# A change to a kernel

A Trainium2 kernel in Tile. Each change is traced through the code before it is run; then its result is given, and at the end why.

## The inputs

From the reference program:

~~~python
D_MODEL = 1024
BATCH = 1
SEQ = 4096
DEPTH = 1
HEAD_DIM = 64
SB_HEADS = 8
SW_HEADS = 8
SW_KV_HEADS = 2
SB_WIDTH = SB_HEADS * HEAD_DIM
SW_WIDTH = SW_HEADS * HEAD_DIM
SW_KV_WIDTH = SW_KV_HEADS * HEAD_DIM
MIX_WIDTH = SB_WIDTH + SW_WIDTH
WINDOW = 128
BLOCK = 128
RMS_EPS = 1e-6
NEG_INF = -1e30
IN_SPLIT_SIZES = (SB_WIDTH, SB_WIDTH, SB_WIDTH, SB_WIDTH, SW_WIDTH, SW_KV_WIDTH, SW_KV_WIDTH, SW_WIDTH)
IN_WIDTH = 4 * SB_WIDTH + 2 * SW_WIDTH + 2 * SW_KV_WIDTH
kernel_name = "hymba_stickbreak_swa_sink_adaln"
_drawn_inputs = setup_inputs
def setup_inputs(seed: int = 0) -> dict:
    key = jax.random.key(seed)
    ks = jax.random.split(key, 11)
    D = D_MODEL
    x = jax.random.normal(ks[0], (BATCH, SEQ, D), jnp.float32)
    c = jax.random.normal(ks[1], (BATCH, D), jnp.float32)
    w_ada = jax.random.normal(ks[2], (DEPTH, D, 3 * D), jnp.float32) * (0.5 * D ** -0.5)
    b_ada = jax.random.normal(ks[3], (DEPTH, 3 * D), jnp.float32) * 0.01
    norm_g = 1.0 + 0.01 * jax.random.normal(ks[4], (DEPTH, D), jnp.float32)
    w_in = jax.random.normal(ks[5], (DEPTH, D, IN_WIDTH), jnp.float32) * (D ** -0.5)
    sinks = jax.random.normal(ks[6], (DEPTH, SW_HEADS), jnp.float32) * 0.5
    w_out = jax.random.normal(ks[7], (DEPTH, MIX_WIDTH, D), jnp.float32) * (MIX_WIDTH ** -0.5)
    final_g = 1.0 + 0.01 * jax.random.normal(ks[8], (D,), jnp.float32)
    return {"x": x, "c": c, "w_ada": w_ada, "b_ada": b_ada, "norm_g": norm_g,
            "w_in": w_in, "sinks": sinks, "w_out": w_out, "final_g": final_g}
def setup_inputs(seed=0):
    import zlib
    import numpy as np
    out = dict(_drawn_inputs(seed))
    spreads = {}
    factors = {'b_ada': 8.0, 'norm_g': 8.0, 'sinks': 200.0, 'final_g': 200.0}
    for name, (base, spread) in spreads.items():
        noise = np.random.default_rng([zlib.crc32(name.encode()), seed]).standard_normal(out[name].shape)
        drawn = base * np.exp(spread * noise) if base else spread * noise
        out[name] = __import__('jax').numpy.asarray(drawn.astype(out[name].dtype))
    for name, factor in factors.items():
        out[name] = (out[name] * factor).astype(out[name].dtype)
    return out
~~~

## The kernel

This version passes the check below. Parts that the changes do not touch are left out, as marked.

~~~python
from contextlib import ExitStack
import concourse.bass as bass
import concourse.tile as tile
from concourse import mybir
from concourse._compat import with_exitstack
F32 = mybir.dt.float32
F16 = mybir.dt.float16
BF16 = mybir.dt.bfloat16
I32 = mybir.dt.int32
U8 = mybir.dt.uint8
AF = mybir.ActivationFunctionType
ALU = mybir.AluOpType
PSUM = bass.MemoryType.PSUM
DRAM = bass.MemoryType.DRAM
D = 1024
KD = D // 128
NCH = 26
VCH = (8, 9, 10, 11, 21)
SBQ, SBK, SBV, SBG, SWQ, SWK, SWV, SWG = 0, 4, 8, 12, 16, 20, 21, 22
T = 512
NB = T // 128
EPS = 1e-6
HS = 16.0
WS = 1024.0
PROJ = 1.0 / (HS * WS)
YS = 1.0 / 16.0
OUTS = 1.0 / (YS * WS)
NEG = -1e30
OORD = (4, 5, 6, 7, 0, 1, 2, 3)
TICK = 5200.0
LAG, LAG2, TAIL = 8000.0, 3000.0, 2500.0
PASSES = ((0, 0), (0, 1), (1, 0))
REACH = 64
class Ring:
    def __init__(self, pool, n):
        self.pool, self.n, self.at = pool, n, {}
    def tile(self, shape, dtype, tag=None, name=None):
        if tag is None:
            return self.pool.tile(shape, dtype, name=name)
        i = self.at.get(tag, 0)
        self.at[tag] = i + 1
        return self.pool.tile(shape, dtype, tag=f"{tag}{i % self.n}", name=name)
class Kern:
    def __init__(self, tc, x, c, w_ada, b_ada, norm_g, w_in, sinks, w_out, final_g, out):
        self.tc, self.nc = tc, tc.nc
        self.x, self.c, self.w_ada, self.b_ada, self.norm_g = x[0], c, w_ada[0], b_ada, norm_g
        self.w_in, self.sinks, self.w_out, self.final_g, self.out = w_in[0], sinks, w_out[0], final_g, out[0]
        self.S = self.x.shape[0]
        self.NS = self.S // T
        self.general = False
    def open_const(self, ctx):
        tc, nc = self.tc, self.nc
        p = ctx.enter_context(tc.tile_pool(name="const", bufs=1))
        self.const = p
        d = ctx.enter_context(tc.tile_pool(name="dram", bufs=1, space=DRAM))
        self.wsc = {i: d.tile([128, KD, 2, 128], F16, name=f"wsc{i}") for i in range(NCH) if i not in VCH}
        self.ident = p.tile([128, 128], F32, name="ident")
        self.wo = p.tile([128, KD, 2, D], F16, name="wo")
        self.wv = p.tile([128, KD, 2, 640], F16, name="wv")
        self.bias = p.tile([128, 256], BF16, name="bias")
        self.d1 = p.tile([128, 4, 128 + REACH], U8, name="d1")
        self.ones = p.tile([128, 1], F32, name="ones")
        self.arow = d.tile([1, D], F32, name="arow")
        self.srow = d.tile([1, D], F32, name="srow")
        self.a16 = p.tile([128, KD], F32, name="a16")
        self.s16 = p.tile([128, KD], F32, name="s16")
        self.sink = p.tile([128, 8], F32, name="sink")
        self.nsink = p.tile([128, 8], F32, name="nsink")
        self.mh = p.tile([128, 1], F32, name="mh")
        self.alive = p.tile([128, 4], F32, name="alive")
    def open_work(self, ctx, sfx, bufs):
        self.P = {}
        for nm, n in bufs.items():
            kw = dict(space=PSUM) if nm in ("mm", "z", "pv") else {}
            self.P[nm] = Ring(ctx.enter_context(self.tc.tile_pool(name=nm + sfx, bufs=1, **kw)), n)
    def f32t(self):
        return self.P["f"].tile([128, D], F32, tag="f", name="f")
    def mm(self):
        return self.P["mm"].tile([128, 512], F32, tag="mm", name="mm")
    def setup_small(self):
        nc = self.nc
        P = self.P
        rows = P["f"].tile([40, 128], F32, tag="f", name="rows")
# ... lines 84 to 94 left out
        col = self.const.tile([128, 40], F32, name="col")
        nc.vector.tensor_copy(col, ps[:, 0:40])
        cond = self.const.tile([128, KD], F32, name="cond")
        nc.scalar.activation(cond, col[:, 0:8], AF.Sigmoid)
        nc.vector.tensor_tensor(out=cond, in0=cond, in1=col[:, 0:8], op=ALU.mult)
        self.col, self.cond = col, cond
    def mod_part(self, which, k, st):
        nc = self.nc
        acc = self.acc0
        ck = self.cond[:, k:k + 1]
        if k == 0:
            nc.vector.tensor_scalar(out=acc, in0=st, scalar1=ck, scalar2=None, op0=ALU.mult)
        else:
            nc.vector.scalar_tensor_tensor(out=acc, in0=st, scalar=ck, in1=acc, op0=ALU.mult, op1=ALU.add)
    def mod_load(self, which, k, st):
        self.nc.sync.dma_start(out=st, in_=self.w_ada[k * 128:(k + 1) * 128, which * D:(which + 1) * D])
    def bc(self, name):
        return self.P["bc"].tile([128, D], F32, tag="bc", name=name)
    def mod_cols(self, which):
        nc = self.nc
        ps = self.P["pv"].tile([128, 512], F32, tag="pv", name="modps")
        for j in range(KD):
            nc.tensor.matmul(out=ps[:, j:j + 1], lhsT=self.acc0[:, j * 128:(j + 1) * 128], rhs=self.ones[:, 0:1],
                             start=True, stop=True)
        mod = self.const.tile([128, KD], F32, name=f"mod{which}")
        o = 16 + which * KD
        nc.vector.tensor_tensor(out=mod, in0=ps[:, 0:KD], in1=self.col[:, o:o + KD], op=ALU.add)
        return mod
    def setup_x0(self):
        nc = self.nc
        stage = self.wo.rearrange("p m e n -> p m (e n)").bitcast(F32)
# ... lines 126 to 129 left out
        xT = self.P["hT"].tile([128, KD, T], F32, tag="hT", name="xT")
        hT = self.new_hT(0)
# ... lines 132 to 134 left out
        for k in range(KD):
            self.mod_part(1, k, stage[:, k])
            self.mod_load(0, k, stage[:, k])
        for b in range(2, NB):
            self.x_norm(xs[b], hT[:, b, 0])
        self.run_later(9)
        scale = self.mod_cols(1)
        nc.vector.tensor_scalar(out=self.a16, in0=scale, scalar1=1.0, scalar2=HS, op0=ALU.add, op1=ALU.mult)
        nc.vector.tensor_tensor(out=self.a16, in0=self.a16, in1=self.col[:, 8:16], op=ALU.mult)
        for k in range(KD):
            ps = self.mm()
            for b in range(NB):
                nc.tensor.transpose(ps[:, b * 128:(b + 1) * 128], xs[b][:, k * 128:(k + 1) * 128], self.ident)
            nc.scalar.activation(xT[:, k, :], ps, AF.Identity, scale=self.a16[:, k:k + 1])
        self.stage_load()
        self.stage_load()
        self.stage_load()
        for k in range(KD):
            self.mod_part(0, k, stage[:, k])
        shift = self.mod_cols(0)
        self.stage_split()
        nc.vector.tensor_scalar(out=self.s16, in0=shift, scalar1=HS, scalar2=None, op0=ALU.mult)
        self.spare = xT
        for k in range(KD):
            xk = xT[:, k, :].rearrange("p (b t) -> p b t", t=128)
            nc.scalar.activation(hT[:, :, 0, k, :], xk, AF.Identity, bias=self.s16[:, k:k + 1])
            nc.vector.scalar_tensor_tensor(out=hT[:, :, 1, k, :], in0=xk, scalar=self.s16[:, k:k + 1],
                                           in1=hT[:, :, 0, k, :], op0=ALU.add, op1=ALU.subtract)
        for row, col in ((self.arow, self.a16), (self.srow, self.s16)):
            nc.sync.dma_start(out=row.rearrange("o (k p) -> p (o k)", p=128), in_=col)
    def new_hT(self, s):
        self.hT[s] = self.P["hT"].tile([128, NB, 2, KD, 128], F16, tag="hT", name="hT")
        return self.hT[s]
    def setup_masks(self):
        nc = self.nc
        nc.sync.dma_start(out=self.sink, in_=self.sinks.to_broadcast([128, 8]))
        nc.vector.tensor_scalar(out=self.nsink, in0=self.sink, scalar1=-1.0, scalar2=None, op0=ALU.mult)
        rel = self.P["nb"].tile([128, 256], F32, tag="nb", name="rel")
        nc.gpsimd.iota(rel, pattern=[[-1, 256]], base=128, channel_multiplier=1,
                       allow_small_or_imprecise_dtypes=True)
        nc.vector.tensor_scalar(out=self.bias, in0=rel, scalar1=-1.0, scalar2=None, op0=ALU.mult)
        nc.gpsimd.affine_select(out=self.bias, in_=self.bias, pattern=[[-1, 256]], compare_op=ALU.is_ge,
                                fill=NEG, base=128, channel_multiplier=1)
        nc.gpsimd.affine_select(out=self.bias, in_=self.bias, pattern=[[1, 256]], compare_op=ALU.is_ge,
                                fill=NEG, base=-1, channel_multiplier=-1)
        self.stick_ends(self.d1, REACH)
    def stick_ends(self, out, reach):
        nc = self.nc
        d1 = self.P["beta"].tile([128, 4, 128 + reach], F32, tag="beta", name="d1f")
        nc.gpsimd.memset(d1, 1.0)
        nc.gpsimd.affine_select(out=d1, in_=d1, pattern=[[0, 4], [1, 128 + reach]], compare_op=ALU.is_ge,
                                fill=0.0, base=-reach, channel_multiplier=-1)
        nc.vector.tensor_copy(out, d1)
    def setup_wo_items(self):
        nc = self.nc
        st, seen = {}, set()
        def load(i):
            if i >= 2 * KD or i in seen:
                return
            seen.add(i)
            t = st[i] = self.spare.rearrange("p (a b) t -> p a (b t)", b=2)[:, i % 4, :]
            if i < KD:
                self.mod_load(2, i, t)
            else:
                nc.sync.dma_start(out=t, in_=self.w_out[(i - KD) * 128:(i - KD + 1) * 128, :])
        def gates(i):
            self.mod_part(2, i, st.pop(i))
        def bcast():
            gb = st["gb"] = self.acc0
            for k in range(KD):
                sl = gb[:, k * 128:(k + 1) * 128]
                nc.vector.scalar_tensor_tensor(out=sl, in0=self.ident, scalar=self.col[:, 32 + k:33 + k], in1=sl,
                                               op0=ALU.mult, op1=ALU.add)
            ones = self.f32t()[:, 0:128]
            nc.vector.memset(ones, 1.0)
            self.later(5, lambda: spread(ones))
        def spread(ones):
            gb = st["gb"]
            pss = [self.mm(), self.mm()]
            for n in range(2):
                nc.tensor.matmul(out=pss[n], lhsT=ones, rhs=gb[:, n * 512:(n + 1) * 512], start=True, stop=True)
            for n in range(2):
                nc.vector.tensor_scalar(out=gb[:, n * 512:(n + 1) * 512], in0=pss[n], scalar1=WS, scalar2=None,
                                        op0=ALU.mult)
        def wo(i):
            t = st.pop(i)
            m = i - KD
            nc.vector.tensor_tensor(out=t, in0=t, in1=st["gb"], op=ALU.mult)
            self.later(2, lambda: halves(t, m))
        def halves(t, m):
            nc.scalar.activation(self.wo[:, m, 0, :], t, AF.Copy)
            nc.gpsimd.tensor_tensor(out=self.wo[:, m, 1, :], in0=t, in1=self.wo[:, m, 0, :], op=ALU.subtract)
        def first():
            for i in range(3):
                load(i)
        def step(i):
            load(i + 3 if i < KD else i + 2)
            gates(i) if i < KD else wo(i)
        out = [(0.0, first)] + [(0.0, lambda i=i: step(i)) for i in range(KD)] + [(0.0, bcast)]
        out += [(0.0, lambda: None)] * 3 + [(0.0, lambda i=i: step(i)) for i in range(KD, 2 * KD)]
        return out
    def stage_load(self):
        if self.spos[0] < len(self.sorder):
            c = self.sorder[self.spos[0]]
            self.spos[0] += 1
            st = self.f32t().rearrange("p (k n) -> p k n", n=128)
            self.nc.sync.dma_start(out=st, in_=self.w_in[:, c * 128:(c + 1) * 128].rearrange("(k p) n -> p k n", p=128))
            self.staged.append(st)
    def stage_split(self):
        nc = self.nc
        if self.spos[1] >= self.spos[0]:
            return
        c = self.sorder[self.spos[1]]
        self.spos[1] += 1
        st = self.staged.pop(0)
        if SBV <= c < SBV + 4:
            dst = self.wv[:, :, :, (c - SBV) * 128:(c - SBV + 1) * 128]
        elif c == SWV:
            dst = self.wv[:, :, :, 512:640]
        else:
            dst = self.wq[(0, c)] = self.P["w"].tile([128, KD, 2, 128], F16, tag="w", name="w")
        nc.scalar.activation(dst[:, :, 0, :], st, AF.Copy, scale=WS)
        nc.vector.scalar_tensor_tensor(out=dst[:, :, 1, :], in0=st, scalar=WS, in1=dst[:, :, 0, :],
                                       op0=ALU.mult, op1=ALU.subtract)
        if c not in VCH:
            self.later(4, lambda: nc.sync.dma_start(out=self.wsc[c][:], in_=dst))
    def w_prefetch(self, s, c):
        t = self.wq[(s, c)] = self.P["w"].tile([128, KD, 2, 128], F16, tag="w", name="w")
        self.nc.scalar.dma_start(out=t, in_=self.wsc[c][:])
    def load_fg(self):
        self.fg = self.bc("fg")
        self.nc.sync.dma_start(out=self.fg, in_=self.final_g.unsqueeze(0).to_broadcast([128, D]))
    def load_mod(self):
        self.ab, self.sb = self.bc("ab"), self.bc("sb")
        self.nc.sync.dma_start(out=self.ab, in_=self.arow.to_broadcast([128, D]))
        self.nc.sync.dma_start(out=self.sb, in_=self.srow.to_broadcast([128, D]))
    def rinv(self, ssq):
        nc = self.nc
        r = self.P["sm"].tile([128, 1], F32, tag="r", name="r")
        nc.gpsimd.tensor_scalar(out=r, in0=ssq, scalar1=1.0 / D, scalar2=EPS, op0=ALU.mult, op1=ALU.add)
        nc.gpsimd.tensor_tensor(out=r, in0=r, in1=self.mh, op=ALU.pow)
        return r
    def x_load(self, src):
        xt = self.f32t()
        self.nc.sync.dma_start(out=xt, in_=src)
        return xt
    def ssq(self, xt, junk):
        junk = junk.rearrange("p k t -> p (k t)").bitcast(BF16)
        ssq = self.P["sm"].tile([128, 1], F32, tag="ssq", name="ssq")
        self.nc.scalar.activation(junk, xt, AF.Square, accum_out=ssq)
        return self.rinv(ssq)
    def x_norm(self, xt, junk):
        r = self.ssq(xt, junk)
        self.later(2, lambda: self.nc.vector.tensor_scalar(out=xt, in0=xt, scalar1=r, scalar2=None, op0=ALU.mult))
    def later(self, n, fn):
        if self.general:
            fn()
        else:
            self.deferred.append([n, fn])
    def run_later(self, n=1):
        todo = self.deferred
        self.deferred = []
        for d in todo:
            d[0] -= n
            if d[0] <= 0:
                d[1]()
            else:
                self.deferred.append(d)
    def x_items(self, s, row0):
        nc = self.nc
        st = {}
        def load(b):
            if b == 0:
                self.load_mod()
            st[b] = self.x_load(self.x[bass.ds(row0 + b * 128, 128), :])
        def norm(b):
            xt = st[b]
            r = self.ssq(xt, self.hT[s][:, b, 0])
            self.later(2, lambda: modulate(xt, r))
        def modulate(xt, r):
            nc.vector.scalar_tensor_tensor(out=xt, in0=xt, scalar=r, in1=self.ab, op0=ALU.mult, op1=ALU.mult)
            nc.gpsimd.tensor_tensor(out=xt, in0=xt, in1=self.sb, op=ALU.add)
        def split(b):
            xt = st.pop(b)
            hl = self.P["hl"].tile([128, 2, D], F16, tag="hl", name="hl")
            nc.scalar.activation(hl[:, 0], xt, AF.Copy)
            nc.gpsimd.tensor_tensor(out=hl[:, 1], in0=xt, in1=hl[:, 0], op=ALU.subtract)
            self.later(5, lambda: transpose(b, hl))
        def transpose(b, hl):
            for e in range(2):
                nc.sync.dma_start_transpose(out=self.hT[s][:, b, e], in_=hl[:, e, :])
        return [[(0.0, lambda f=f, b=b: f(b)) for f in (load, norm, split)] for b in range(NB)]
    def chunk_items(self, s, c, evac):
        nc = self.nc
        st = {}
        items = []
        def part(k0):
            if k0 == 0:
                st["ps"] = self.mm()
                self.advance_w(s)
            elif k0 == 4 and s == 0 and self.spos[1] < 13:
                self.advance_w(s)
            w, hT, ps = self.wq[(s, c)], self.hT[s], st["ps"]
            for k in range(k0, k0 + 2):
                for i, (a, b) in enumerate(PASSES):
                    nc.tensor.matmul(out=ps, lhsT=w[:, k, a, :], rhs=hT[:, :, b, k, :],
                                     start=(k == 0 and i == 0), stop=(k == KD - 1 and i == 2))
            if k0 == KD - 2:
                evac(ps)
                del self.wq[(s, c)]
        for k0 in range(0, KD, 2):
            items.append((1300.0, lambda k0=k0: part(k0)))
        return items
    def split_heads(self, ps, dst, scale=(PROJ, PROJ)):
        nc = self.nc
        a, b = scale
        nc.scalar.activation(dst[0:64, 0], ps[0:64], AF.Copy, scale=a)
        nc.scalar.activation(dst[64:128, 1], ps[64:128], AF.Copy, scale=b)
        nc.vector.scalar_tensor_tensor(out=dst[64:128, 0], in0=ps[0:64], scalar=a, in1=dst[0:64, 0],
                                       op0=ALU.mult, op1=ALU.subtract)
        nc.vector.scalar_tensor_tensor(out=dst[0:64, 1], in0=ps[64:128], scalar=b, in1=dst[64:128, 1],
                                       op0=ALU.mult, op1=ALU.subtract)
    def evac_q(self, s, pair):
        def f(ps):
            nc = self.nc
            t = self.P["q"].tile([128, 2, 2, T], F16, tag="q", name="q")
            h = 2 * (pair - 4)
            self.split_heads(ps, t[:, 0], (PROJ, PROJ) if pair < 4 else (PROJ * 2.0 ** (h - 2), PROJ * 2.0 ** (h - 1)))
            self.later(1, lambda: turn(t))
            self.q[(s, pair)] = t
        def turn(t):
            for a, b in ((0, 64), (64, 0)):
                self.nc.scalar.dma_start(out=t[a:a + 64, 1], in_=t[b:b + 64, 0])
        return f
    def evac_k(self, s, pair, pool):
        def f(ps):
            t = self.P[pool].tile([128, 2, T], F16, tag=pool, name=pool)
            self.split_heads(ps, t)
            self.k[(s, pair)] = t
        return f
    def evac_g(self, s, pair):
        def f(ps):
            nc = self.nc
            t = self.P["gs"].tile([128, T], F32, tag="gs", name="gs")
            nc.scalar.activation(t, ps, AF.Sigmoid, scale=PROJ)
            nc.vector.scalar_tensor_tensor(out=t, in0=ps, scalar=PROJ * YS / WS, in1=t, op0=ALU.mult, op1=ALU.mult)
            self.g[(s, pair)] = t
        return f
    def v_items(self, s, blk0):
        nc = self.nc
        st = {}
        def evac(ps, tb, cols):
            if tb not in st:
                st[tb] = self.v[blk0 + tb] = self.P["v"].tile([128, 2, 640], F16, tag="v", name="v")
            else:
                self.vready.add(blk0 + tb)
            t = st[tb]
            nc.scalar.activation(t[:, 0, cols], ps, AF.Copy, scale=PROJ)
            nc.vector.scalar_tensor_tensor(out=t[:, 1, cols], in0=ps, scalar=PROJ, in1=t[:, 0, cols],
                                           op0=ALU.mult, op1=ALU.subtract)
        def part(tb, k0):
            if k0 == 0:
                st["ps"] = self.mm()
            hT, ps = self.hT[s], st["ps"]
            for k in range(k0, k0 + 2):
                for i, (b, a) in enumerate(PASSES):
                    nc.tensor.matmul(out=ps, lhsT=hT[:, tb, b, k, :], rhs=self.wv[:, k, a, 0:512],
                                     start=(k == 0 and i == 0), stop=(k == KD - 1 and i == 2))
            if k0 == KD - 2:
                evac(ps, tb, slice(0, 512))
        def shared(tb):
            hT = self.hT[s]
            if tb == 0:
                st["sw"] = self.mm()
            ps = st["sw"][:, tb * 128:(tb + 1) * 128]
            for k in range(KD):
                for i, (b, a) in enumerate(PASSES):
                    nc.tensor.matmul(out=ps, lhsT=hT[:, tb, b, k, :], rhs=self.wv[:, k, a, 512:640],
                                     start=(k == 0 and i == 0), stop=(k == KD - 1 and i == 2))
            if tb == NB - 1:
                for b in range(NB):
                    evac(st["sw"][:, b * 128:(b + 1) * 128], b, slice(512, 640))
        items = []
        for tb in range(NB):
            items.append([(1300.0, lambda tb=tb, k0=k0: part(tb, k0)) for k0 in range(0, KD, 2)])
        items.append([(1350.0, lambda tb=tb: shared(tb)) for tb in range(NB)])
        return items
    def att_s1(self, s, pair, g, st):
        nc = self.nc
        P = self.P
# ... lines 425 to 427 left out
        kp = self.kp[4 if sw else pair]
        z = P["z"].tile([128, 4, 256], F32, tag="z", name="z")
        k0 = 0 if sw or self.general else 128 - REACH
        W = 256 - k0
# ... lines 432 to 451 left out
        if not sw:
            nb = P["nb"].tile([128, 4, W], F32, tag="nb", name="nb")
            be = P["beta"].tile([128, 4, W], F32, tag="beta", name="beta")
# ... lines 455 to 471 left out
        else:
            sp = P["nb"].tile([128, 4, 256], F32, tag="nb", name="sp")
            p = P["beta"].tile([128, 4, 256], F32, tag="beta", name="p")
            nm = P["sm"].tile([128, 4], F32, tag="nm", name="nm")
            sm = P["sm"].tile([128, 4], F32, tag="smm", name="smm")
            es = P["sm"].tile([128, 4], F32, tag="es", name="es")
# ... lines 478 to 503 left out
    def split_w(self, st):
        nc = self.nc
        w, k0 = st["w32"], st["k0"]
        t = st["w"] = self.P["w16"].tile([128, 2, D], F16, tag="w16", name="w16")
        t4 = t.rearrange("p e (u n) -> p e u n", n=256)
        hi, lo = t4[:, 0, :, k0:256], t4[:, 1, :, k0:256]
        if k0:
            nc.gpsimd.memset(t4[:, :, :, 0:k0], 0.0)
        nc.scalar.activation(hi, w, AF.Copy, scale=WS)
        nc.vector.scalar_tensor_tensor(out=lo, in0=w, scalar=WS, in1=hi, op0=ALU.mult, op1=ALU.subtract)
    def att_s2(self, st):
        wT = st["wT"] = self.P["wT"].tile([128, 2, KD, 128], F16, tag="wT", name="wT")
        for e in range(2):
            self.nc.sync.dma_start_transpose(out=wT[:, e], in_=st["w"][:, e, :])
    def att_s3(self, s, pair, g, st, blk0):
        nc = self.nc
        sw = pair >= 4
        wT = st["wT"].rearrange("p e (h c) n -> p e h (c n)", h=2)
        pv = self.P["pv"].tile([128, 256], F32, tag="pv", name="pv")
# ... lines 523 to 531 left out
        cols = slice(g * 256, (g + 1) * 256)
        if self.general and not sw:
            nc.vector.tensor_copy(self.acc[:, pair, cols], pv)
            return
        self.gate(s, pair, g, pv)
    def gate(self, s, pair, g, pv):
        nc = self.nc
        if g == 0:
            self.yT[(s, pair)] = self.P["yT"].tile([128, 2, T], F16, tag="yT", name="yT")
        y = self.yT[(s, pair)]
        cols = slice(g * 256, (g + 1) * 256)
        y32 = self.g[(s, pair)][:, cols]
        nc.vector.tensor_tensor(out=y32, in0=pv, in1=y32, op=ALU.mult)
        nc.vector.tensor_copy(y[:, 0, cols], y32)
        nc.gpsimd.tensor_tensor(out=y[:, 1, cols], in0=y32, in1=y[:, 0, cols], op=ALU.subtract)
    def o_items(self, s, tb, row0):
        nc = self.nc
        st = {}
        items = []
        rows = bass.ds(row0 + tb * 128, 128)
        def norm(xt):
            if self.general or s + 2 >= self.NS:
                junk = self.hT[s if self.general else self.NS][:, tb, 0]
            else:
                junk = self.f32t().bitcast(F16)[:, 0:D].rearrange("p (k t) -> p k t", t=128)
            r = self.ssq(xt, junk)
            self.later(2, lambda: store(xt, r))
        def store(xt, r):
            nc.vector.scalar_tensor_tensor(out=xt, in0=xt, scalar=r, in1=self.fg, op0=ALU.mult, op1=ALU.mult)
            nc.sync.dma_start(out=self.out[rows, :], in_=xt)
        def part(n, ms):
            if n == 0 and ms[0] == OORD[0]:
                st["x"] = self.f32t()
                nc.sync.dma_start(out=st["x"], in_=self.x[rows, :])
            if ms[0] == OORD[0]:
                st[n] = self.mm()
            ps = st[n]
            for m in ms:
                y = self.yT[(s, m)]
                for i, (a, b) in enumerate(PASSES):
                    nc.tensor.matmul(out=ps, lhsT=y[:, a, tb * 128:(tb + 1) * 128],
                                     rhs=self.wo[:, m, b, n * 512:(n + 1) * 512],
                                     start=(m == OORD[0] and i == 0), stop=(m == OORD[-1] and i == 2))
            if ms[-1] == OORD[-1]:
                xt = st["x"]
                sl = slice(n * 512, (n + 1) * 512)
                nc.vector.scalar_tensor_tensor(out=xt[:, sl], in0=ps, scalar=OUTS, in1=xt[:, sl],
                                               op0=ALU.mult, op1=ALU.add)
# ... lines 580 to 582 left out
        for n in range(2):
            groups = [OORD[0:2], OORD[2:4], OORD[4:6], OORD[6:7], OORD[7:8]]
            items.append([(650.0 * len(ms), lambda n=n, ms=ms: part(n, ms)) for ms in groups])
        return items
    def o_block(self, s, tb, row0):
        return [it for half in self.o_items(s, tb, row0) for it in half]
    def advance_w(self, s):
        if s == 0 and self.spos[1] < len(self.sorder):
            self.stage_load()
            self.stage_split()
        elif s != "G" and self.wpos < len(self.worder):
            self.w_prefetch(*self.worder[self.wpos])
            self.wpos += 1
    def main(self):
        nc = self.nc
        NS = self.NS
        self.hT, self.q, self.k, self.g, self.v, self.yT, self.wq = {}, {}, {}, {}, {}, {}, {}
        self.kp = [self.P["kp"].tile([128, 2, 128], F16, name=f"kp{i}") for i in range(5)]
        order = [SWK, SWG, SWG + 1, SWG + 2, SWQ, SWQ + 1, SWG + 3, SWQ + 2, SWQ + 3]
        for p in range(4):
            order += [SBK + p, SBQ + p, SBG + p]
        self.worder = [(s, c) for s in range(1, NS) for c in order]
        self.sorder = [SWK, SWG, SWG + 1, SWG + 2, SBV, SWQ, SBV + 1, SWQ + 1, SBV + 2, SWG + 3, SBV + 3, SWV] + order[7:]
        self.spos, self.staged = [0, 0], []
        self.wpos = 0
        self.vready, self.deferred = {-1}, []
        self.acc0 = self.bc("acc0")
        self.setup_small()
        self.setup_masks()
        for i in range(5):
            nc.gpsimd.memset(self.kp[i], 0.0)
        v0 = self.P["v"].tile([128, 2, 640], F16, tag="v", name="v")
        nc.gpsimd.memset(v0, 0.0)
        self.v[-1] = v0
        self.setup_x0()
        self.stage_load()
        self.stage_split()
        fill = []
        ticks = []
        self.groups = []
        extra = self.setup_wo_items()
        beat = [0]
        def add(items, after=-1):
            for ns, f in items:
                fill.append((ns, f, after))
                beat[0] += 1
                if extra and beat[0] >= 4 and beat[0] % 5 in (0, 2):
                    fill.append((0.0, extra.pop(0)[1], -1))
        def pair_groups(s, pair):
            for g in range(2):
                self.groups.append((len(fill), s, pair, g))
        last_group = {}
        for s in range(NS):
            xi = self.x_items(s + 1, (s + 1) * T) if s + 1 < NS else []
            xat = {}
            when = ((2, 4, 6, 8), (3, 5, 7, 9), (4, 6, 8, 10)) if s else ((0, 2, 4, 6), (1, 3, 5, 7), (2, 4, 6, 8))
            for b, its in enumerate(xi):
                for i, it in enumerate(its):
                    xat.setdefault(when[i][b], []).append(it)
            unit = [0]
            def step(items, after=-1):
                add(items, after)
                if s:
                    add(xat.get(unit[0], []))
                unit[0] += 1
            if s:
                add([(0.0, lambda s=s: self.new_hT(s + 1))])
            step(self.chunk_items(s, SWK, self.evac_k(s, 4, "ksw")))
            for p in range(3):
                step(self.chunk_items(s, SWG + p, self.evac_g(s, 4 + p)))
            vi = self.v_items(s, s * NB)
            step(self.chunk_items(s, SWQ, self.evac_q(s, 4)))
            pair_groups(s, 4)
            nv = 5 if s else 3
            vo = [0, 1, 4, 2, 3]
            for i in vo[:nv]:
                step(vi[i])
            for p in range(1, 4):
                if p == 2:
                    add(self.chunk_items(s, SWG + 3, self.evac_g(s, 7)))
                step(self.chunk_items(s, SWQ + p, self.evac_q(s, 4 + p)))
                pair_groups(s, 4 + p)
                if s > 0 and p == 1:
                    add([(0.0, self.load_fg)])
                if s > 0:
                    add(self.o_block(s - 1, p - 1, (s - 1) * T), last_group[s - 1])
                elif p < 3:
                    add(vi[vo[2 + p]])
            if s > 0:
                add(self.o_block(s - 1, 3, (s - 1) * T), last_group[s - 1])
            for p in range(4):
                if s == 0 and p == 0:
                    assert not extra, len(extra)
                    add([(0.0, lambda: self.new_hT(1))])
                chunks = [self.chunk_items(s, SBK + p, self.evac_k(s, p, "ksb")),
                          self.chunk_items(s, SBQ + p, self.evac_q(s, p)),
                          self.chunk_items(s, SBG + p, self.evac_g(s, p))]
                for j, ch in enumerate(chunks):
                    for it in ch:
                        add([it])
                    if s == 0:
                        add(xat.get(3 * p + j, []))
                pair_groups(s, p)
            assert not extra
            last_group[s] = len(self.groups) - 1
        add([(0.0, self.load_fg)])
        for t0 in range(0, NB, 2):
            halves = [h for tb in (t0, t0 + 1) for h in self.o_items(NS - 1, tb, (NS - 1) * T)]
            for h in halves:
                add(h[:-1], len(self.groups) - 3)
            for h in halves:
                add(h[-1:], len(self.groups) - 2 + t0 // 2)
        G = self.groups
        state = [dict() for _ in G]
        nt = 2 * len(G) + 4
        done_s3 = [-1]
        def run_tick(t):
            g = t // 2
            if t % 2 == 0:
                if g < len(G):
                    _, s, p, gg = G[g]
                    self.att_s1(s, p, gg, state[g])
                return
            if g >= 2:
                _, s, p, gg = G[g - 2]
# ... lines 708 to 715 left out
        def ready(t, i):
            g = t // 2
            if t % 2 == 0:
                return g >= len(G) or G[g][0] <= i
            if g >= 2:
                _, s, p, gg = G[g - 2]
                return (s * NB + 2 * gg + 1) in self.vready
            return True
# ... lines 724 to 731 left out
        for i, (ns, f, after) in enumerate(fill):
# ... lines 733 to 746 left out
    def reach_flag(self):
        nc = self.nc
        m = self.P["sm"].tile([128, 1], F32, tag="ssq", name="am")
        nc.vector.tensor_reduce(out=m, in_=self.alive, op=ALU.max, axis=mybir.AxisListType.X)
        ps = self.P["pv"].tile([128, 512], F32, tag="pv", name="reach")
        nc.tensor.transpose(ps[0:1, 0:128], m, self.ident)
        nc.vector.tensor_reduce(out=m[0:1], in_=ps[0:1, 0:128], op=ALU.max, axis=mybir.AxisListType.X)
        self.flag = self.const.tile([1, 1], I32, name="flag")
        nc.vector.tensor_scalar(out=self.flag, in0=m[0:1], scalar1=0.0, scalar2=None, op0=ALU.is_gt)
    def older(self, qb, idx):
        nc = self.nc
        P = self.P
        kt = P["kv"].tile([128, 8, 128], F16, tag="ko", name="ko")
        vt = P["kv"].tile([128, 2, 512], F16, tag="vo", name="vo")
        nc.sync.dma_start(out=kt, in_=self.kd[bass.ds(idx, 1)].rearrange("o p h n -> (o p) h n"))
        nc.sync.dma_start(out=vt, in_=self.vd[bass.ds(idx, 1)].rearrange("o p j n -> (o p) j n"))
        z = P["z"].tile([128, 8, 128], F32, tag="z", name="zo")
        for h in range(8):
            for j in range(2):
                nc.tensor.matmul(out=z[:, h, :], lhsT=self.q[("G", h // 2)][:, j, h % 2, qb * 128:(qb + 1) * 128],
                                 rhs=kt[:, h, :], start=(j == 0), stop=(j == 1))
        st = {"w": P["w16"].tile([128, 2, D], F16, tag="w16", name="w16o")}
        for e in range(2):
            nb = P["nb"].tile([128, 4, 129], F32, tag="nb", name="nbo")
            be = P["beta"].tile([128, 4, 128], F32, tag="beta", name="beo")
            d1 = P["d1"].tile([128, 4, 129], F32, tag="d1", name="d1o")
# ... lines 773 to 784 left out
            w, t = be.rearrange("p u n -> p (u n)"), st["w"][:, :, 512 * e:512 * e + 512]
            nc.scalar.activation(t[:, 0], w, AF.Copy, scale=WS)
            nc.vector.scalar_tensor_tensor(out=t[:, 1], in0=w, scalar=WS, in1=t[:, 0], op0=ALU.mult, op1=ALU.subtract)
        self.att_s2(st)
        wT = st["wT"]
        pv = P["pv"].tile([128, 4, 128], F32, tag="pv", name="pvo")
        for p in range(4):
            for i, (a, b) in enumerate(PASSES):
                for h in range(2):
                    c = (2 * p + h) * 64
                    nc.tensor.matmul(out=pv[h * 64:(h + 1) * 64, p, :], lhsT=vt[:, a, c:c + 64],
                                     rhs=wT[:, b, 2 * p + h, :], start=(i == 0), stop=(i == 2), skip_group_check=True)
        acc = self.acc[:, :, qb * 128:(qb + 1) * 128]
        nc.vector.tensor_tensor(out=acc, in0=pv, in1=acc, op=ALU.add)
    def run_general(self, ctx):
        tc, nc = self.tc, self.nc
        NS = self.NS
        self.general = True
        self.open_work(ctx, "g", dict(f=3, hT=1, w=2, q=4, ksb=1, ksw=1, kp=1, v=4, nb=1, beta=1, w16=1, wT=1, gs=5,
                                      hl=1, bc=2, yT=8, sm=4, d1=1, kv=1, gp=1, mm=4, z=1, pv=2))
        dp = ctx.enter_context(tc.tile_pool(name="dramg", bufs=1, space=DRAM))
        nblk = NS * NB + 3
        self.kd = dp.tile([nblk, 128, 8, 128], F16, name="kd")
        self.vd = dp.tile([nblk, 128, 2, 512], F16, name="vd")
        gp = self.P["gp"]
        self.acc = gp.tile([128, 4, T], F32, name="acc")
        self.carry = gp.tile([128, NB, 8], F32, name="carry")
        self.bias0 = gp.tile([128, 256], BF16, name="bias0")
        self.d1 = gp.tile([128, 4, 256], U8, name="d1g")
        self.stick_ends(self.d1, 128)
        vprev = gp.tile([128, 2, 640], F16, name="vprev")
        self.kp = [self.P["kp"].tile([128, 2, 128], F16, name=f"kpg{i}") for i in range(5)]
        for t in self.kp + [vprev]:
            nc.vector.memset(t, 0.0)
        nc.vector.tensor_copy(self.bias0, self.bias)
        nc.vector.memset(self.bias0[:, 0:128], NEG)
        zero = self.P["f"].tile([128, 1024], F16, tag="f", name="zero")
# ... lines 822 to 825 left out
        def run(items):
            for _, f in items:
                f()
        with tc.For_i(0, NS, 1) as s:
            self.hT, self.q, self.k, self.g, self.v, self.yT, self.wq = {}, {}, {}, {}, {}, {}, {}
            row0 = s * T
            def chunk(c, evac):
                self.w_prefetch("G", c)
                run(self.chunk_items("G", c, evac))
            def attend(pair):
                for g in range(2):
                    st = {}
                    self.att_s1("G", pair, g, st)
                    self.split_w(st)
                    self.att_s2(st)
                    self.att_s3("G", pair, g, st, 0)
# ... lines 842 to 855 left out
            for p in range(4):
                chunk(SBK + p, self.evac_k("G", p, "ksb"))
                kt = self.k[("G", p)]
                for tb in range(NB):
                    nc.sync.dma_start(
                        out=self.kd[bass.ds(s * NB + (tb + 3), 1), :, 2 * p:2 * p + 2, :].rearrange(
                            "o p h n -> (o p) h n"),
                        in_=kt[:, :, tb * 128:(tb + 1) * 128])
                chunk(SBQ + p, self.evac_q("G", p))
                chunk(SBG + p, self.evac_g("G", p))
                attend(p)
            with tc.For_i(0, s * NB + 2, 1) as jj:
                for qb in range(NB):
                    idx = nc.s_assert_within(s * NB - jj + (qb + 1), 0, NS * NB + 2,
                                             skip_runtime_bounds_check_because="jj is at most s * NB + 1")
                    self.older(qb, idx)
            for p in range(4):
                for g in range(2):
                    self.gate("G", p, g, self.acc[:, p, g * 256:(g + 1) * 256])
            self.load_fg()
            for tb in range(NB):
                run(self.o_block("G", tb, row0))
            nc.vector.tensor_copy(vprev, self.v[NB - 1])
            nc.vector.tensor_copy(self.bias0, self.bias)
BUFS = dict(f=4, hT=2, w=3, q=2, ksb=2, ksw=1, kp=1, v=5, nb=1, beta=1, w16=1, wT=2, gs=4, hl=1, bc=2, yT=12, sm=2,
            mm=4, z=1, pv=2)
def finish(tc, kn):
    reach = tc.nc.values_load(kn.flag[0:1, 0:1], min_val=0, max_val=1)
    with tc.If(reach > 0):
        with ExitStack() as gctx:
            kn.run_general(gctx)
@with_exitstack
def body(ctx, tc, x, c, w_ada, b_ada, norm_g, w_in, sinks, w_out, final_g, out):
    kn = Kern(tc, x, c, w_ada, b_ada, norm_g, w_in, sinks, w_out, final_g, out)
    kn.open_const(ctx)
    with ExitStack() as wctx:
        kn.open_work(wctx, "", BUFS)
        with tc.manual_schedule():
            kn.main()
    finish(tc, kn)
_INS = ["x", "c", "w_ada", "b_ada", "norm_g", "w_in", "sinks", "w_out", "final_g"]
def kernel(**inputs):
    import numpy as _np
    import concourse.bacc as _bacc
    from concourse.bass_utils import run_bass_kernel_spmd as _run
    nc = _bacc.Bacc("TRN2", target_bir_lowering=False, num_devices=1)
    arrays, args = {}, []
    for name in _INS:
        a = _np.ascontiguousarray(inputs[name])
        arrays[f"in_{name}_dram"] = a
        args.append(nc.dram_tensor(f"in_{name}_dram", a.shape, mybir.dt.from_np(a.dtype), kind="ExternalInput").ap())
    args.append(nc.dram_tensor("out_0_dram", tuple(inputs["x"].shape), F32, kind="ExternalOutput").ap())
    with tile.TileContext(nc) as tc:
        body(tc, *args)
    r = _run(nc, [arrays], core_ids=[0])
    return r.results[0]["out_0_dram"]
~~~

## The check

Each version is built for the chip and then run in the instruction-level simulator with its race detector on. The run must end, and the outputs must be finite and agree with the reference within bounds. A version can fail by a data race, a semaphore race, a deadlock, NaN or inf, wrong values, a read of memory that it has not written, or a refusal by the build. The simulator fills memory that was never written with NaN and refuses most reads of bytes that still belong to an earlier tile. Tile gives a tile its slot at its first write; tiles of one tag take their slots in the order in which the code first writes them, while other ready work may be reordered; a deadlock over slots is found when the kernel is built.

## Change 1, to the kernel above

~~~diff
--- before.py
+++ after.py
@@ -154,7 +154,6 @@
         shift = self.mod_cols(0)
         self.stage_split()
         nc.vector.tensor_scalar(out=self.s16, in0=shift, scalar1=HS, scalar2=None, op0=ALU.mult)
-        self.spare = xT
         for k in range(KD):
             xk = xT[:, k, :].rearrange("p (b t) -> p b t", t=128)
             nc.scalar.activation(hT[:, :, 0, k, :], xk, AF.Identity, bias=self.s16[:, k:k + 1])
@@ -187,52 +186,45 @@
         nc.vector.tensor_copy(out, d1)
     def setup_wo_items(self):
         nc = self.nc
-        st, seen = {}, set()
-        def load(i):
-            if i >= 2 * KD or i in seen:
-                return
-            seen.add(i)
-            t = st[i] = self.spare.rearrange("p (a b) t -> p a (b t)", b=2)[:, i % 4, :]
-            if i < KD:
-                self.mod_load(2, i, t)
-            else:
-                nc.sync.dma_start(out=t, in_=self.w_out[(i - KD) * 128:(i - KD + 1) * 128, :])
-        def gates(i):
-            self.mod_part(2, i, st.pop(i))
+        pool = self.P["yT"].pool
+        half = lambda i, name: pool.tile([128, 512], F32, tag=f"yT{i}", name=name)
+        gb = [half(8 + n, "gb") for n in range(2)]
+        raw = self.wo.rearrange("p m e n -> p m (e n)").bitcast(F32)
+        st = {}
+        def gates(k):
+            ck = self.cond[:, k:k + 1]
+            for n in range(2):
+                t = raw[:, k, n * 512:(n + 1) * 512]
+                if k == 0:
+                    nc.vector.tensor_scalar(out=gb[n], in0=t, scalar1=ck, scalar2=None, op0=ALU.mult)
+                else:
+                    nc.vector.scalar_tensor_tensor(out=gb[n], in0=t, scalar=ck, in1=gb[n], op0=ALU.mult, op1=ALU.add)
+            self.later(4, lambda: nc.sync.dma_start(out=raw[:, k], in_=self.w_out[k * 128:(k + 1) * 128, :]))
         def bcast():
-            gb = st["gb"] = self.acc0
             for k in range(KD):
-                sl = gb[:, k * 128:(k + 1) * 128]
+                sl = gb[k // 4][:, (k % 4) * 128:(k % 4 + 1) * 128]
                 nc.vector.scalar_tensor_tensor(out=sl, in0=self.ident, scalar=self.col[:, 32 + k:33 + k], in1=sl,
                                                op0=ALU.mult, op1=ALU.add)
-            ones = self.f32t()[:, 0:128]
+            ones = st["ones"] = half(10, "onesq")[:, 0:128]
             nc.vector.memset(ones, 1.0)
-            self.later(5, lambda: spread(ones))
-        def spread(ones):
-            gb = st["gb"]
+        def spread():
             pss = [self.mm(), self.mm()]
             for n in range(2):
-                nc.tensor.matmul(out=pss[n], lhsT=ones, rhs=gb[:, n * 512:(n + 1) * 512], start=True, stop=True)
+                nc.tensor.matmul(out=pss[n], lhsT=st["ones"], rhs=gb[n], start=True, stop=True)
             for n in range(2):
-                nc.vector.tensor_scalar(out=gb[:, n * 512:(n + 1) * 512], in0=pss[n], scalar1=WS, scalar2=None,
-                                        op0=ALU.mult)
-        def wo(i):
-            t = st.pop(i)
-            m = i - KD
-            nc.vector.tensor_tensor(out=t, in0=t, in1=st["gb"], op=ALU.mult)
+                nc.vector.tensor_scalar(out=gb[n], in0=pss[n], scalar1=WS, scalar2=None, op0=ALU.mult)
+        def wo(m):
+            t = [half(10 + n, "wot") for n in range(2)]
+            for n in range(2):
+                nc.vector.tensor_tensor(out=t[n], in0=raw[:, m, n * 512:(n + 1) * 512], in1=gb[n], op=ALU.mult)
             self.later(2, lambda: halves(t, m))
         def halves(t, m):
-            nc.scalar.activation(self.wo[:, m, 0, :], t, AF.Copy)
-            nc.gpsimd.tensor_tensor(out=self.wo[:, m, 1, :], in0=t, in1=self.wo[:, m, 0, :], op=ALU.subtract)
-        def first():
-            for i in range(3):
-                load(i)
-        def step(i):
-            load(i + 3 if i < KD else i + 2)
-            gates(i) if i < KD else wo(i)
-        out = [(0.0, first)] + [(0.0, lambda i=i: step(i)) for i in range(KD)] + [(0.0, bcast)]
-        out += [(0.0, lambda: None)] * 3 + [(0.0, lambda i=i: step(i)) for i in range(KD, 2 * KD)]
-        return out
+            for n in range(2):
+                sl = slice(n * 512, (n + 1) * 512)
+                nc.scalar.activation(self.wo[:, m, 0, sl], t[n], AF.Copy)
+                nc.gpsimd.tensor_tensor(out=self.wo[:, m, 1, sl], in0=t[n], in1=self.wo[:, m, 0, sl], op=ALU.subtract)
+        return [lambda k=k: self.mod_load(2, k, raw[:, k]) for k in range(KD)] + \
+            [lambda k=k: gates(k) for k in range(KD)] + [bcast, spread] + [lambda m=m: wo(m) for m in range(KD)]
     def stage_load(self):
         if self.spos[0] < len(self.sorder):
             c = self.sorder[self.spos[0]]
@@ -315,15 +307,17 @@
             nc.vector.scalar_tensor_tensor(out=xt, in0=xt, scalar=r, in1=self.ab, op0=ALU.mult, op1=ALU.mult)
             nc.gpsimd.tensor_tensor(out=xt, in0=xt, in1=self.sb, op=ALU.add)
         def split(b):
-            xt = st.pop(b)
-            hl = self.P["hl"].tile([128, 2, D], F16, tag="hl", name="hl")
-            nc.scalar.activation(hl[:, 0], xt, AF.Copy)
-            nc.gpsimd.tensor_tensor(out=hl[:, 1], in0=xt, in1=hl[:, 0], op=ALU.subtract)
-            self.later(5, lambda: transpose(b, hl))
-        def transpose(b, hl):
+            xt = st[b]
+            hi = self.P["hi"].tile([128, D], F16, tag="hi", name="hi")
+            lo = xt.bitcast(F16)[:, 0:D]
+            nc.scalar.activation(hi, xt, AF.Copy)
+            nc.gpsimd.tensor_tensor(out=lo, in0=xt, in1=hi, op=ALU.subtract)
+            st[b] = (hi, lo)
+        def turn(b):
+            hl = st.pop(b)
             for e in range(2):
-                nc.sync.dma_start_transpose(out=self.hT[s][:, b, e], in_=hl[:, e, :])
-        return [[(0.0, lambda f=f, b=b: f(b)) for f in (load, norm, split)] for b in range(NB)]
+                nc.sync.dma_start_transpose(out=self.hT[s][:, b, e], in_=hl[e])
+        return [[(0.0, lambda f=f, b=b: f(b)) for f in (load, norm, split, turn)] for b in range(NB)]
     def chunk_items(self, s, c, evac):
         nc = self.nc
         st = {}
@@ -550,11 +544,8 @@
         items = []
         rows = bass.ds(row0 + tb * 128, 128)
         def norm(xt):
-            if self.general or s + 2 >= self.NS:
-                junk = self.hT[s if self.general else self.NS][:, tb, 0]
-            else:
-                junk = self.f32t().bitcast(F16)[:, 0:D].rearrange("p (k t) -> p k t", t=128)
-            r = self.ssq(xt, junk)
+            hi = self.P["hi"].tile([128, D], F16, tag="hi", name="junk")
+            r = self.ssq(xt, hi.rearrange("p (k t) -> p k t", t=128))
             self.later(2, lambda: store(xt, r))
         def store(xt, r):
             nc.vector.scalar_tensor_tensor(out=xt, in0=xt, scalar=r, in1=self.fg, op0=ALU.mult, op1=ALU.mult)
@@ -626,8 +617,8 @@
             for ns, f in items:
                 fill.append((ns, f, after))
                 beat[0] += 1
-                if extra and beat[0] >= 4 and beat[0] % 5 in (0, 2):
-                    fill.append((0.0, extra.pop(0)[1], -1))
+                if extra and (beat[0] % 4 == 0 or 6 <= beat[0] < 20 and beat[0] % 2 == 0):
+                    fill.append((0.0, extra.pop(0), -1))
         def pair_groups(s, pair):
             for g in range(2):
                 self.groups.append((len(fill), s, pair, g))
@@ -635,18 +626,17 @@
         for s in range(NS):
             xi = self.x_items(s + 1, (s + 1) * T) if s + 1 < NS else []
             xat = {}
-            when = ((2, 4, 6, 8), (3, 5, 7, 9), (4, 6, 8, 10)) if s else ((0, 2, 4, 6), (1, 3, 5, 7), (2, 4, 6, 8))
+            o, e = (0, 4) if s else (9, 3)
+            when = [[o + i + 3 * b for b in range(NB)] for i in (0, 1, 2, e)]
             for b, its in enumerate(xi):
                 for i, it in enumerate(its):
                     xat.setdefault(when[i][b], []).append(it)
             unit = [0]
             def step(items, after=-1):
                 add(items, after)
-                if s:
-                    add(xat.get(unit[0], []))
+                add(xat.pop(unit[0], []))
                 unit[0] += 1
-            if s:
-                add([(0.0, lambda s=s: self.new_hT(s + 1))])
+            add([(0.0, lambda s=s: self.new_hT(s + 1))])
             step(self.chunk_items(s, SWK, self.evac_k(s, 4, "ksw")))
             for p in range(3):
                 step(self.chunk_items(s, SWG + p, self.evac_g(s, 4 + p)))
@@ -659,7 +649,7 @@
                 step(vi[i])
             for p in range(1, 4):
                 if p == 2:
-                    add(self.chunk_items(s, SWG + 3, self.evac_g(s, 7)))
+                    step(self.chunk_items(s, SWG + 3, self.evac_g(s, 7)))
                 step(self.chunk_items(s, SWQ + p, self.evac_q(s, 4 + p)))
                 pair_groups(s, 4 + p)
                 if s > 0 and p == 1:
@@ -667,23 +657,17 @@
                 if s > 0:
                     add(self.o_block(s - 1, p - 1, (s - 1) * T), last_group[s - 1])
                 elif p < 3:
-                    add(vi[vo[2 + p]])
+                    step(vi[vo[2 + p]])
             if s > 0:
                 add(self.o_block(s - 1, 3, (s - 1) * T), last_group[s - 1])
             for p in range(4):
-                if s == 0 and p == 0:
-                    assert not extra, len(extra)
-                    add([(0.0, lambda: self.new_hT(1))])
                 chunks = [self.chunk_items(s, SBK + p, self.evac_k(s, p, "ksb")),
                           self.chunk_items(s, SBQ + p, self.evac_q(s, p)),
                           self.chunk_items(s, SBG + p, self.evac_g(s, p))]
-                for j, ch in enumerate(chunks):
-                    for it in ch:
-                        add([it])
-                    if s == 0:
-                        add(xat.get(3 * p + j, []))
+                for ch in chunks:
+                    step(ch)
                 pair_groups(s, p)
-            assert not extra
+            assert not extra and not xat, (len(extra), xat)
             last_group[s] = len(self.groups) - 1
         add([(0.0, self.load_fg)])
         for t0 in range(0, NB, 2):
@@ -801,7 +785,7 @@
         NS = self.NS
         self.general = True
         self.open_work(ctx, "g", dict(f=3, hT=1, w=2, q=4, ksb=1, ksw=1, kp=1, v=4, nb=1, beta=1, w16=1, wT=1, gs=5,
-                                      hl=1, bc=2, yT=8, sm=4, d1=1, kv=1, gp=1, mm=4, z=1, pv=2))
+                                      hi=2, bc=2, yT=8, sm=4, d1=1, kv=1, gp=1, mm=4, z=1, pv=2))
         dp = ctx.enter_context(tc.tile_pool(name="dramg", bufs=1, space=DRAM))
         nblk = NS * NB + 3
         self.kd = dp.tile([nblk, 128, 8, 128], F16, name="kd")
@@ -877,7 +861,7 @@
                 run(self.o_block("G", tb, row0))
             nc.vector.tensor_copy(vprev, self.v[NB - 1])
             nc.vector.tensor_copy(self.bias0, self.bias)
-BUFS = dict(f=4, hT=2, w=3, q=2, ksb=2, ksw=1, kp=1, v=5, nb=1, beta=1, w16=1, wT=2, gs=4, hl=1, bc=2, yT=12, sm=2,
+BUFS = dict(f=4, hT=2, w=3, q=2, ksb=2, ksw=1, kp=1, v=5, nb=1, beta=1, w16=1, wT=2, gs=4, hi=2, bc=2, yT=12, sm=2,
             mm=4, z=1, pv=2)
 def finish(tc, kn):
     reach = tc.nc.values_load(kn.flag[0:1, 0:1], min_val=0, max_val=1)
~~~

### Trace

1. The hunks, in order.
   - setup_x0: `self.spare = xT` goes, so xT (tag hT0) ends with setup.
   - setup_wo_items: w_ada part 2 and w_out are staged in `raw`, a float32 view of self.wo. gb, ones and wot become [128,512] F32 tiles on tags yT8 to yT11.
   - x_items: hl becomes a `hi` tile plus `lo` inside xt, and the transposes become a fourth item, `turn`.
   - o_items norm: junk moves to a `hi` tile.
   - main: new beat rule, new `when` table, new_hT(s+1) for every s, v parts and SWG+3 counted as units.
   - Pools: hl=1 becomes hi=2, in both BUFS and run_general.

2. Space and shapes. hl was 2·1024·2 = 4096 B; two hi tiles are 2·2048 = 4096 B. A yT tile is 2·512·2 = 2048 B and a half is 512·4 = 2048 B. `Ring` names tags yT0 to yT11 with n=12, so 8 to 11 exist. Space does not grow.

3. Can `raw` be overwritten too early? wo is [128,8,2,1024] F16, so raw[:,k] is 4096 B, exactly wo[:,k]. The setup readers `self.mod_part(0, k, stage[:, k])` are issued before any extra, and the mod_load writes the same tile, so Tile orders them. gates(k) reads raw[:,k] twice, and only then does `self.later(4, ...)` load w_out rows k there; k is the function's argument, so it binds correctly. wo(m) reads both halves into t; halves(t,m), deferred by 2, writes wo[:,m] from t alone. In halves, n=0 writes columns 0:512 of both e planes, and nothing then needs raw[:,m]. Closed.

4. Does extra run out in time? Extras fire at beats 4,6,...,18 (the eight loads), 20,24,...,48 (gates 0 to 7), 52 (bcast), 56 (spread), 60,...,88 (wo 0 to 7). Sweep 0 adds 1 + 26·4 + 16 = 121 items, so the list is empty at the assert. gates(7)'s w_out load comes soon after beat 48, well before wo(7) at 88. o_block(0) comes in sweep 1, after all halves.

5. Tags yT8 to yT11. Sweep 0 uses yT0 to yT7 for its eight pairs, and sweep 1 starts at yT8. gb is first written by gates(0) and last read by wo(7), both in sweep 0. On yT10 the order is ones, then wot 0 to 7; ones is last read by spread's matmuls, before wo(0). ones covers 128 columns, all set by the memset and the only ones read. spread's two mm tiles come at beat 56, after the last part of unit 12 has evacuated its own; the ring has 4. Closed.

6. Units. Sweep 0: SWK 0, SWG 1-3, SWQ 4, v 5-7, SWQ+1 8, v 9, SWG+3 10, SWQ+2 11, v 12, SWQ+3 13, chunks 14-25. Loads fall at 9,12,15,18, norms at 10,13,16,19, splits at 11,14,17,20, turns at 12,15,18,21. Later sweeps: loads 0,3,6,9 and turns 4,7,10,13. All lie below 26, so `xat` empties. In a shared unit the earlier b goes first: turn(0), then load(1).

7. Does the f ring (4 slots) deadlock now that xt lives until turn? A later stage_load on the sync queue could wait for a transpose behind it.
   - Sweep 0: after unit 8, loads/splits stand at 15/13, since setup leaves 4/2, units 0-4 advance twice and unit 8 once. Then: xt0, load16 (unit 10, on load13's slot, split at 8), load17 (unit 11, on load14's slot, split at 10), turn(0), xt1 (on load15's slot, split at 11), load18 (unit 13, on xt0's slot, already turned).
   - A middle trip: xt1, units 13, 14, 15 take three slots, turn(1), xt2 takes xt1's slot. The unit 13 staging is split at unit 15, before unit 16 reuses it.
   - Last: xt3, units 19, 20, 21, turn(3); load 26 is at unit 21, the last.
   - Sweep s≥1: four xt, then o_block 0 takes xt0's slot (turned at 4), o_block 1 xt1's (7), o_block 2 xt2's (10), o_block 3 xt3's, turned at 13 just before. No cycle.

8. The hi ring (2). Sweep s≥1: split0 a, split1 b (u5), split2 a (u8; turn0 was u4), o-norm 0 b (turn1 was u7), split3 a (u11; turn2 was u10), o-norm 1 b, o-norm 2 a after turn3 (u13), o-norm 3 b. Every reuse follows its turn. Sweep 0 turns one unit after each split. Closed.

9. bc ring (2): acc0 bc0, ab bc1, sb bc0; sweep 1: ab bc1, sb bc0, fg bc1. norm(3) now sits in unit 10, directly before load_fg, and modulate is deferred by 2. Could load_fg be emitted before the modulate that reads ab? Possibly; the run_later call site is left out. fg's first write then waits for ab's release, that is for one Vector instruction whose inputs (xt3 from unit 9, r, ab) were all issued earlier. Nothing it needs lies behind fg on the sync queue, so this costs delay, not a cycle, and fg cannot overwrite ab. In sweep 0, sb takes acc0's slot; acc0 is no longer used after mod_cols(0).

10. `lo = xt.bitcast(F16)[:, 0:D]` is written by the GpSimd subtract that reads xt. Element i is read at bytes 4i to 4i+3 and written at 2i to 2i+1, so each write lands on element i//2, already consumed in ascending order. hi is written from xt first, and the subtract reads hi, so the Scalar read is finished. The Trainium skill's GPSIMD page has each core keep its own 16 partitions in ordinary compute, so the preceding in-place add crosses no core. The skill's overlap warning concerns Vector two-port modes, not this engine.

11. Transposes. `in_=hl[e]` is 2-byte, 128 partitions by 1024, unit step, SBUF destination, all on the sync queue with att_s2's. The DMA page's hazard of two transposing streams does not arise. The evac_q DMAs on Scalar are plain copies.

12. hT. In sweep 0, new_hT(1) takes xT's slot, whose last readers are in setup_x0; the first write is norm's junk at unit 10. hT[8] is now created and never written; with no first write it asks for no slot. In run_general split, turn and the norm of o_items use `hi`, opened there with 2; the call lines for x_items are left out.

13. Weighing: no certain fault appears. The riskiest accesses are lo inside xt, closed by 2i ≤ 4i and `turn` preceding reuse in the f ring, and fg on ab's slot, closed by the release wait. The forecast is a pass, with residual doubt over the left-out lines and the unwritten hT[8].

Verdict before the run: it passes the check (chance of passing: 79 in 100).

### Result

The version passed the check. It also gave the right result on a Trainium2 chip.

## Why change 1 passed

A near version deadlocked:

~~~text
DeadlockException: Deadlock detected!
Tile f_1172 (needed by I-1173, InstDMACopy from kernel.py::233) is waiting for a slot of tag 'f0' of pool 'f' (bufs=1); all of that tag's slots are held by f_871.
Tile w16_1302 (needed by I-1303, InstActivation from kernel.py::507) is waiting for a slot of tag 'w160' of pool 'w16' (bufs=1); all of that tag's slots are held by w16_1163.
If the tiles on a line above must be live at the same time, raise bufs= for their tag or give some of them another tag.
  line 895, in kernel: with tile.TileContext(nc) as tc:
~~~

From that version to this one (the hunks that bear on the fault; 7 others are left out):

~~~diff
--- before.py
+++ after.py
@@ -629,6 +627,6 @@
             xi = self.x_items(s + 1, (s + 1) * T) if s + 1 < NS else []
             xat = {}
-            o = 1 if s else 8
-            when = [[o + i + 3 * b for b in range(NB)] for i in (0, 1, 2, 5)]
+            o, e = (0, 4) if s else (9, 3)
+            when = [[o + i + 3 * b for b in range(NB)] for i in (0, 1, 2, e)]
             for b, its in enumerate(xi):
                 for i, it in enumerate(its):
~~~

The change could most easily have broken on the f ring, four one-buffer tags. `lo` now lies inside xt, so xt is held until `turn`, whose transposes go on the sync queue, as does the `stage_load` DMA.

By the printed counters, loads/splits stand at 15/13 after unit 8. Here `o, e = (0, 4) if s else (9, 3)` puts xt0's load after unit 9 and its turn after unit 12. Load16 (unit 10), load17 (unit 11) and xt1 (unit 12) take the other three slots. Load18, in unit 13, reuses xt0's slot once turn(0) has been emitted.

The near version has `o = 1 if s else 8` and offset 5, so xt0 loads after unit 8 and turns after unit 13. Load16, load17 and xt1 again fill the rest, but load18 comes at the start of unit 13, ahead of turn(0). It needs xt0's slot, and the transposes that free it stand behind it on sync.

The message names `f_1172` for the DMA at kernel.py::233, `stage_load`, held by `f_871`, likely xt0. `w16_1302` waits behind `w16_1163`, likely because the `att_s2` transposes stand behind the same blocked queue.

The deciding rule comes from code and message: under `tc.manual_schedule()`, a slot's releasing instruction must be emitted before its next user on that queue.

The trace in hindsight. The forecast was right. Step 7 decided it: it walks the f ring for sweep 0 and places "load18 (unit 13, on xt0's slot, already turned)", the very spot where the near version deadlocked. Its counts hold: 15/13 after unit 8, load 26 at unit 21. 

The pass settles in the simulator the doubts over fg on ab's slot (step 9) and the never-written hT[8] (step 12). The chip run gave the right result too.

Steps 8, 9 and 12 leaned on left-out lines: the call of `norm` in o_items, the place of `run_later`, and the x_items calls in run_general. Whether these inputs entered run_general is not shown.

To carry over. When a change keeps a ring tile alive until a later DMA on the same queue, list that tag's next allocations by unit and check that the DMA which frees the slot is emitted before the DMA that reuses it.
